# A change to a kernel

A Trainium2 kernel in Tile for eight cores. Each change is traced through the code before it is run; then its result is given, and at the end why.

## The inputs

From the reference program:

~~~python
D_MODEL = 2048
BATCH = 1
SEQ = 256
DEPTH = 2
HEAD_DIM = 128
N_HEADS = D_MODEL // HEAD_DIM
N_SB_HEADS = N_HEADS // 2
N_FOX_HEADS = N_HEADS - N_SB_HEADS
Q_BLOCK = 128
POOL_WINDOWS = (2, 4, 8, 16)
N_POOL_GROUPS = len(POOL_WINDOWS)
POOL_GROUP = D_MODEL // N_POOL_GROUPS
D_FF = ((int(8 * D_MODEL / 3) + 255) // 256) * 256
CONV_WIDTH = 3
N_MOD = 6
EPS = 1e-6
N_ATTN_LAYERS = (DEPTH + 1) // 2
N_POOL_LAYERS = DEPTH // 2
kernel_name = "stickbreak_fox_pool_convffn_adaln"
_drawn_inputs = setup_float32
def setup_float32(seed: int = 0) -> dict:
    key = jax.random.key(0)
    ks = jax.random.split(key, 16)
    n = jax.random.normal
    D, F2 = D_MODEL, 2 * D_FF
    return {
        "x": n(ks[0], (BATCH, SEQ, D), jnp.float32),
        "c": n(ks[1], (BATCH, D), jnp.float32),
        "w_mod": n(ks[2], (DEPTH, D, N_MOD * D), jnp.float32) * (0.5 * D ** -0.5),
        "b_mod": n(ks[3], (DEPTH, N_MOD * D), jnp.float32) * 0.02,
        "norm_gain": 1.0 + 0.1 * n(ks[4], (DEPTH, 2, D), jnp.float32),
        "w_attn_in": n(ks[5], (N_ATTN_LAYERS, D, 3 * D + N_FOX_HEADS), jnp.float32) * D ** -0.5,
        "b_forget": jax.random.uniform(ks[6], (N_ATTN_LAYERS, N_FOX_HEADS), jnp.float32, 1.0, 4.0),
        "w_attn_out": n(ks[7], (N_ATTN_LAYERS, D, D), jnp.float32) * D ** -0.5,
        "w_pool": n(ks[8], (N_POOL_LAYERS, N_POOL_GROUPS, POOL_GROUP, POOL_GROUP), jnp.float32) * POOL_GROUP ** -0.5,
        "pool_scale": 1.0 + 0.1 * n(ks[9], (N_POOL_LAYERS, D), jnp.float32),
        "w_up": n(ks[10], (DEPTH, D, F2), jnp.float32) * D ** -0.5,
        "conv_w": n(ks[11], (DEPTH, CONV_WIDTH, F2), jnp.float32) * CONV_WIDTH ** -0.5,
        "conv_b": n(ks[12], (DEPTH, F2), jnp.float32) * 0.02,
        "w_down": n(ks[13], (DEPTH, D_FF, D), jnp.float32) * D_FF ** -0.5,
        "final_gain": 1.0 + 0.1 * n(ks[14], (D,), jnp.float32),
    }
def setup_float32(seed=0):
    import zlib
    import numpy as np
    out = dict(_drawn_inputs(seed))
    spreads = {}
    factors = {'conv_b': 7.199}
    for name, (base, spread) in spreads.items():
        noise = np.random.default_rng([zlib.crc32(name.encode()), seed]).standard_normal(out[name].shape)
        drawn = base * np.exp(spread * noise) if base else spread * noise
        out[name] = __import__('jax').numpy.asarray(drawn.astype(out[name].dtype))
    for name, factor in factors.items():
        out[name] = (out[name] * factor).astype(out[name].dtype)
    return out
def setup_inputs():
    return {k: jnp.asarray(v).astype(jnp.bfloat16) for k, v in setup_float32(0).items()}
~~~

## The kernel

This version passes the check below.

~~~python
import ml_dtypes
import numpy as np
from concourse import bass, mybir
F32 = mybir.dt.float32
BF = mybir.dt.bfloat16
ACT = mybir.ActivationFunctionType
OP = mybir.AluOpType
AX = mybir.AxisListType
GROUPS = [list(range(8))]
D = 2048
KT = 16
FF = 5632
HID = 704
C0 = 384
C1 = HID - C0
EPS = 1e-6
NEG = -1e30
DEPTH_IN_FLIGHT = 3
WM = 6
def input_shard_spec():
    eight = ("core_a", "core_b", "hbm")
    return {
        "x": (None, None, eight),
        "w_attn_out": (None, None, eight),
        "w_pool": (None, ("core_a", "core_b"), None, "hbm"),
        "w_down": (None, eight, None),
    }
def _tables():
    i = np.arange(128)
    bf = ml_dtypes.bfloat16
    common = np.zeros((128, 3, 128), np.float32)
    common[:, 0] = np.eye(128)
    common[:, 1] = np.where(i[:, None] >= i[None, :], NEG, 0.0)
    common[:, 2] = np.where(i[None, :] > i[:, None], NEG, 0.0)
    upper = np.where(i[:, None] >= i[None, :], -1.0, 0.0).astype(np.float32)
    band = np.zeros((8, 128, 3, 128), np.float32)
    per = np.zeros((8, 128, 8 + 256 + 128), np.float32)
    sel = np.zeros((8, 8, 256), np.float32)
    t = np.arange(256)
    for r in range(8):
        w = (2, 4, 8, 16)[r // 2]
        lag = i[None, :] - i[:, None]
        inside = ((lag >= 0) & (lag < w)).astype(np.float32)
        band[r, :, 0] = inside - np.diag(np.minimum(i + 1, w))
        band[r, :, 1] = inside - w * np.eye(128)
        band[r, :, 2] = ((lag + 128 >= 0) & (lag + 128 < w)).astype(np.float32)
        stick = 1.0 if r < 4 else 0.0
        per[r, :, 0] = 1.0 - stick
        per[r, :, 1] = 0.0 if r < 4 else NEG
        per[r, :, 2 + r // 2] = 1.0
        per[r, :, 8:264] = 1.0 / np.minimum(t + 1, w)
        per[r, :, 264:] = upper
        for h in range(2):
            sel[r, 2 * (r % 4) + h, h * 128 : h * 128 + 128] = 1.0
    return common.astype(bf), per, band.astype(bf), sel
def kernel(tc, ins, outs):
    nc = tc.nc
    out = outs[0]
    with (
        tc.sbuf_pool(name="cst", bufs=1) as cst,
        tc.sbuf_pool(name="wts", bufs=1) as wts,
        tc.sbuf_pool(name="tmp", bufs=2) as tmp,
        tc.psum_pool(name="psm", bufs=2) as psm,
        tc.manual_schedule(engines={mybir.EngineType.PE, mybir.EngineType.Activation, mybir.EngineType.DVE}),
    ):
        common_np, fl_np, band_np, sel_np = _tables()
        t_common = nc.inline_tensor(common_np, "t_common")
        t_fl = nc.inline_tensor(fl_np, "t_fl")
        t_band = nc.inline_tensor(band_np, "t_band")
        t_sel = nc.inline_tensor(sel_np, "t_sel")
        nc.scalar.preload_act_table_set("natural_log_exp_and_others")
        pid = nc.sync.partition_id()
        pid_a = nc.scalar.partition_id()
        pid_g = nc.gpsimd.partition_id()
        def ps(tag, dt=F32):
            tag = {"dn": "ms"}.get(tag, tag)
            bufs = 4
            return psm.tile([128, 512 if dt == F32 else 1024], dt, tag=tag, bufs=bufs, name=f"ps_{tag}")
        bulk = []
        def load(dst, src, behind=None):
            ins_ = nc.sync.dma_start(out=dst, in_=src)
            if behind is not None:
                tc.add_manual_dep(
                    ins_.ins,
                    behind.ins.name,
                    mybir.DependencyInfo(mybir.DependencyClass.Sync, mybir.DependencyReason.SCHED_ONLY),
                    reason="let the exchange go first",
                )
            bulk.append(ins_)
            if len(bulk) > DEPTH_IN_FLIGHT:
                tc.add_manual_dep(
                    ins_.ins,
                    bulk[-1 - DEPTH_IN_FLIGHT].ins.name,
                    mybir.DependencyInfo(mybir.DependencyClass.Sync, mybir.DependencyReason.SCHED_ONLY),
                    reason="pace",
                )
            return ins_
        w_mod = [ins["w_mod"][l].rearrange("(k p) c -> p k c", p=128) for l in range(2)]
        def load_mod(l, j):
            parts = []
            for q in range(2):
                w = wts.tile([128, 8, 256], BF, tag="wm", bufs=WM, name="wm")[:]
                load(w, w_mod[l][:, q * 8 : q * 8 + 8, bass.ds(pid * 256 + j * D, 256)])
                parts.append(w)
            return parts
        x_tok = cst.tile([128, 2, 256], BF, name="x_tok")
        nc.scalar.dma_start(out=x_tok[:], in_=ins["x"][0].rearrange("(b p) c -> p b c", p=128))
        common = cst.tile([128, 3, 128], BF, name="common")
        nc.scalar.dma_start(out=common[:], in_=t_common[:])
        c_rows = cst.tile([16, 128], BF, name="c_rows")
        nc.scalar.dma_start(out=c_rows[:], in_=ins["c"][0, :].rearrange("(k p) -> k p", p=128))
        vec_rows = cst.tile([16, 256], BF, name="vec_rows")
        late_rows = cst.tile([2, 256], BF, name="late_rows")
        own_a = pid_a * 256
        nc.scalar.dma_start(
            out=vec_rows[0:12, :], in_=ins["b_mod"].rearrange("l (j c) -> (l j) c", c=D)[:, bass.ds(own_a, 256)]
        )
        nc.scalar.dma_start(
            out=vec_rows[12:16, :], in_=ins["norm_gain"].rearrange("l n c -> (l n) c")[:, bass.ds(own_a, 256)]
        )
        ident = common[:, 0, :]
        mask_s = common[:, 1, :]
        mask_f = common[:, 2, :]
        wm01 = load_mod(0, 1)
        wm00 = load_mod(0, 0)
        mean_w = cst.tile([128, 1], BF, name="mean_w")
        nc.vector.memset(mean_w[:], 1.0 / D)
        ones8 = cst.tile([8, 128], F32, name="ones8")
        nc.vector.memset(ones8[:], 1.0)
        neg_ones = cst.tile([128, 128], F32, name="neg_ones")
        nc.vector.memset(neg_ones[:], -1.0)
        eps_t = cst.tile([128, 1], F32, name="eps_t")
        nc.vector.memset(eps_t[:], EPS)
        one_t = cst.tile([128, 1], F32, name="one_t")
        nc.vector.memset(one_t[:], 1.0)
        class Block:
            def __init__(self, bufs):
                self.cm = tc.collective(replica_groups=GROUPS, shared_outs=[b[:] for b in bufs], sems=len(bufs))
                self.cc = self.cm.__enter__()
                self.bufs = bufs
                self.n = 0
            def send(self, dst, src, **pattern):
                recv = self.cc.sems[self.n]
                buf = self.bufs[self.n]
                self.n += 1
                inc = self.cc.remote_dma_broadcast_einops(dst, src, remote_sem=recv, **pattern)
                self.cc.wait_inc(recv, inc, acquire=[dst])
                return dst
            def gather(self, src, width):
                flat = self.bufs[self.n][:, 0 : 8 * width]
                words = flat.bitcast(F32).rearrange("p (r f) -> p r f", r=8)
                self.send(words, src.bitcast(F32), repeat="R p f -> S p R f")
                return flat.rearrange("p (r f) -> p r f", r=8)
            def alltoall(self, src):
                g = self.bufs[self.n][:, 0:2048].rearrange("p (r f) -> p r f", r=8)
                return self.send(g, src, rearrange="R p S f -> S p R f")
            def close(self):
                assert self.n == len(self.bufs)
                self.cm.__exit__(None, None, None)
        def gx(n):
            return [tmp.tile([128, 8 * 264], BF, tag="gx", bufs=8, name=f"gx{i}") for i in range(n)]
        ss_all = cst.tile([128, 8, 2], F32, name="ss_all")
        blk = Block([ss_all, *gx(2)])
        ss = cst.tile([128, 2], F32, name="ss")
        for b in range(2):
            sq0 = tmp.tile([128, 256], F32, tag="ws", name="sq0", bufs=1)
            nc.scalar.activation(sq0[:], x_tok[:, b, :], ACT.Square, scale=float(D) ** -0.5, accum_out=ss[:, b : b + 1])
        blk.send(ss_all[:], ss[:], repeat="R p t -> S p R t")
        with tc.issue_after(blk.cc.last_trigger.ins):
            nc.gpsimd.dma_start(out=late_rows[0:1, :], in_=ins["pool_scale"][:, bass.ds(pid_g * 256, 256)])
            nc.gpsimd.dma_start(
                out=late_rows[1:2, :],
                in_=ins["final_gain"][bass.ds(pid_g * 256, 256)].rearrange("(o c) -> o c", o=1),
            )
            fl = cst.tile([128, 392], F32, name="fl")
            nc.gpsimd.dma_start(out=fl[:], in_=t_fl[bass.ds(pid_g, 1)].rearrange("a p f -> (a p) f"))
            sel = cst.tile([8, 256], F32, name="sel")
            nc.gpsimd.dma_start(out=sel[:], in_=t_sel[bass.ds(pid_g, 1)].rearrange("a p f -> (a p) f"))
            bfor = cst.tile([8, 1], BF, name="bfor")
            nc.gpsimd.dma_start(out=bfor[:], in_=ins["b_forget"][0, :].rearrange("(h o) -> h o", o=1))
            wf = cst.tile([128, KT, 8], BF, name="wf")
            nc.gpsimd.dma_start(
                out=wf[:], in_=ins["w_attn_in"][0][:, 3 * D : 3 * D + 8].rearrange("(k p) c -> p k c", p=128)
            )
            cv_rows = wts.tile([8, 2, HID], BF, tag="wmix", name="cv_rows")
            for src, row, n in ((ins["conv_w"].rearrange("l t c -> (l t) c"), 0, 6), (ins["conv_b"], 6, 2)):
                nc.gpsimd.dma_start(
                    out=cv_rows[row : row + n], in_=src.rearrange("a (s c) -> a s c", s=2)[:, :, bass.ds(pid_g * HID, HID)]
                )
        not_stick = fl[:, 0:1]
        stick_bias = fl[:, 1:2]
        inv_count = fl[:, 8:264]
        upper = fl[:, 264:392]
        x = cst.tile([128, 2, 256], F32, name="x")
        px = ps("ms", BF)
        for b in range(2):
            for k in range(2):
                nc.tensor.transpose(
                    px[:, k * 256 + b * 128 : k * 256 + b * 128 + 128], x_tok[:, b, k * 128 : k * 128 + 128], ident
                )
        nc.vector.tensor_copy(x[:], px[:, 0:512].rearrange("p (k t) -> p k t", k=2))
        pv = ps("ms", BF)
        nc.tensor.transpose(pv[:, 36:52], c_rows[:], ident[0:16, 0:16])
        cvec = cst.tile([128, 16], F32, name="cvec")
        nc.vector.tensor_copy(cvec[:], pv[:, 36:52])
        cond = cst.tile([128, 16], BF, name="cond")
        ce = tmp.tile([128, 16], F32, name="ce", bufs=1)
        nc.scalar.activation(ce[:], cvec[:], ACT.Exp, scale=-1.0)
        nc.vector.tensor_scalar(ce[:], ce[:], 1.0, None, OP.add)
        nc.vector.reciprocal(ce[:], ce[:])
        nc.vector.tensor_tensor(cond[:], cvec[:], ce[:], OP.mult)
        def columns(rows, n, name):
            pv2 = ps("ms", BF)
            for k in range(2):
                nc.tensor.transpose(pv2[:, k * n : k * n + n], rows[:, k * 128 : k * 128 + 128], ident[0:n, 0:n])
            v = cst.tile([128, 2, n], F32, name=name)
            nc.vector.tensor_copy(v[:], pv2[:, 0 : 2 * n].rearrange("p (k v) -> p k v", k=2))
            return v
        def do_mod(l, j, parts):
            pm = ps("ms")
            for mt in range(2):
                for k in range(KT):
                    nc.tensor.matmul(
                        pm[:, mt : mt + 1],
                        parts[k // 8][:, k % 8, mt * 128 : mt * 128 + 128],
                        cond[:, k : k + 1],
                        start=(k == 0),
                        stop=(k == KT - 1),
                    )
            if not vec_box:
                vec_box.append(columns(vec_rows, 16, "vec"))
            vec = vec_box[0]
            res = cst.tile([128, 2], F32, name=f"mod{l}{j}")
            nc.vector.tensor_tensor(res[:], pm[:, 0:2], vec[:, :, l * 6 + j], OP.add)
            return res
        def mod(l, j):
            return do_mod(l, j, load_mod(l, j))
        def gain_of(l, n, sc):
            vec = vec_box[0]
            res = cst.tile([128, 2], F32, name=f"gain{l}{n}")
            nc.vector.scalar_tensor_tensor(res[:], sc[:], 1.0, vec[:, :, 12 + l * 2 + n], OP.add, OP.mult)
            return res
        def minus(v, name):
            res = cst.tile([128, 2], F32, name=name)
            nc.vector.tensor_scalar(res[:], v[:], -1.0, None, OP.mult)
            return res
        def half_of(t, hf):
            return t[:, :, hf * 128 : hf * 128 + 128]
        big = wts.tile([128, 6 * D], BF, tag="shared", bufs=1, name="wqkv")
        wqkv = big[:].rearrange("p (j k c) -> p j k c", j=3, k=KT)
        w_in = ins["w_attn_in"][0].rearrange("(k p) c -> p k c", p=128)
        def load_qkv(j, behind=None):
            for q in range(2):
                load(
                    wqkv[:, j, q * 8 : q * 8 + 8, :],
                    w_in[:, q * 8 : q * 8 + 8, bass.ds(pid * 256 + j * D, 256)],
                    behind,
                )
        load_qkv(0)
        vec_box = []
        gain = gain_of(0, 0, do_mod(0, 1, wm01))
        sh = do_mod(0, 0, wm00)
        ssum = cst.tile([128, 2], F32, name="ssum0")
        nc.vector.tensor_reduce(ssum[:], ss_all[:].rearrange("p r t -> p t r"), axis=AX.X, op=OP.add)
        diag0 = tmp.tile([128, 2, 128], F32, tag="ws", name="diag0", bufs=1)
        for b in range(2):
            nc.vector.tensor_scalar(diag0[:, b, :], ident, ssum[:, b : b + 1], None, OP.mult)
        p2 = ps("ms")
        nc.tensor.matmul(p2[:, 0:256], neg_ones[:], diag0[:].rearrange("p b t -> p (b t)"), start=True, stop=True)
        rstd = cst.tile([128, 256], F32, name="rstd")
        nc.scalar.activation(rstd[:], p2[:, 0:256], ACT.Ln, bias=eps_t[:], scale=-1.0)
        nc.scalar.activation(rstd[:], rstd[:], ACT.Exp, scale=-0.5)
        xn = tmp.tile([128, 2, 256], F32, tag="spa", name="xn", bufs=1)
        nc.vector.tensor_tensor(xn[:], x[:], rstd[:].unsqueeze(1).to_broadcast([128, 2, 256]), OP.mult)
        hh = {}
        for hf in range(2):
            h = tmp.tile([128, 2, 128], BF, name="h")
            for k in range(2):
                last = nc.vector.tensor_scalar(
                    h[:, k, :], xn[:, k, hf * 128 : hf * 128 + 128], gain[:, k : k + 1], sh[:, k : k + 1], OP.mult, OP.add
                )
            g = blk.gather(h[:].rearrange("p k t -> p (k t)"), 256)
            hh[hf] = g.rearrange("p r (k t) -> p (r k) t", k=2)
        blk.close()
        load_qkv(1, last)
        load_qkv(2)
        wm02 = load_mod(0, 2)
        wm04 = load_mod(0, 4)
        k_sb = cst.tile([128, 2, 256], BF, name="k_sb")
        v_sb = cst.tile([128, 2, 256], BF, name="v_sb")
        neg_f = cst.tile([8, 256], F32, name="neg_f")
        bfor32 = cst.tile([8, 1], F32, name="bfor32")
        nc.vector.tensor_copy(bfor32[:], bfor[:])
        def softplus(dst, z, shape):
            a = tmp.tile(shape, F32, tag="spa", name=f"spa{shape[0]}", bufs=1)
            nc.scalar.activation(a[:], z, ACT.Abs)
            nc.scalar.activation(a[:], a[:], ACT.Exp, scale=-1.0)
            nc.scalar.activation(a[:], a[:], ACT.Ln, bias=one_t[0 : shape[0], :])
            nc.vector.scalar_tensor_tensor(dst, z, 0.0, a[:], OP.max, OP.add)
        blk = Block(gx(4))
        oo = {}
        def attention(hf):
            h = hh[hf]
            nk = hf + 1
            n = 2 * nk * 128
            nkk = nk * 128
            q_sb = tmp.tile([128, 2, 128], BF, name="q_sb")
            def project(j):
                pq = ps("up")
                for hd in range(2):
                    for k in range(KT):
                        nc.tensor.matmul(
                            pq[:, hd * 128 : hd * 128 + 128],
                            wqkv[:, j, k, hd * 128 : hd * 128 + 128],
                            h[:, k, :],
                            start=(k == 0),
                            stop=(k == KT - 1),
                        )
                return pq[:, 0:256].rearrange("p (h t) -> p h t", h=2)
            nc.scalar.activation(q_sb[:], project(0), ACT.Copy, scale=128.0**-0.5)
            yield
            pf = ps("ms")
            for k in range(KT):
                nc.tensor.matmul(pf[0:8, 0:128], wf[:, k, :], h[:, k, :], start=(k == 0), stop=(k == KT - 1))
            zn = tmp.tile([8, 128], F32, tag="y0", name="zn")
            nc.vector.tensor_scalar(zn[:], pf[0:8, 0:128], bfor32[:], -1.0, OP.add, OP.mult)
            spf = tmp.tile([8, 128], F32, tag="y1", name="spf")
            softplus(spf[:], zn[:], [8, 128])
            nc.vector.tensor_tensor_scan(
                neg_f[:, hf * 128 : hf * 128 + 128],
                ones8[:],
                spf[:],
                0.0 if hf == 0 else neg_f[:, 127:128],
                OP.mult,
                OP.add,
            )
            yield
            nc.vector.tensor_copy(half_of(k_sb, hf), project(1))
            yield
            pvv = ps("up")
            for k in range(KT):
                nc.tensor.matmul(
                    pvv[:, 0:256], h[:, k, :], wqkv[:, 2, k, :], start=(k == 0), stop=(k == KT - 1)
                )
            nc.vector.tensor_copy(v_sb[:, hf, :], pvv[:, 0:256])
            yield
            def scores(p, sp4):
                for hd in range(2):
                    for kb in range(nk):
                        dst = p[:, (hd * nk + kb) * 128 : (hd * nk + kb) * 128 + 128]
                        nc.tensor.matmul(
                            dst,
                            k_sb[:, hd, kb * 128 : kb * 128 + 128],
                            q_sb[:, hd, :],
                            start=True,
                            stop=(sp4 is None and kb < hf),
                        )
                        if kb == hf:
                            nc.tensor.matmul(dst, ident, mask_s, start=False, stop=(sp4 is None))
                        if sp4 is not None:
                            if kb + 1 < nk:
                                nc.tensor.matmul(dst, neg_ones[:], sp4[:, hd, kb + 1, :], start=False, stop=False)
                            nc.tensor.matmul(dst, upper[:], sp4[:, hd, kb, :], start=False, stop=True)
            zs = ps("ms")
            scores(zs, None)
            lg = ps("ms")
            for hd in range(2):
                dst = lg[:, hd * nkk : hd * nkk + nkk]
                nc.tensor.matmul(dst, q_sb[:, hd, :], k_sb[:, hd, 0:nkk], start=True, stop=False)
                nc.tensor.matmul(dst, sel[:, hd * 128 : hd * 128 + 128], neg_f[:, 0:nkk], start=False, stop=False)
                nc.tensor.matmul(dst[:, hf * 128 : hf * 128 + 128], ident, mask_f, start=False, stop=True)
            mx = tmp.tile([128, 2], F32, name="mx")
            nc.vector.tensor_reduce(mx[:], lg[:, 0:n].rearrange("p (h k) -> p h k", h=2), axis=AX.X, op=OP.max)
            nc.vector.tensor_scalar(mx[:], mx[:], -1.0, None, OP.mult)
            sp = tmp.tile([128, n], F32, tag="part", name=f"sp{hf}")
            softplus(sp[:], zs[:, 0:n], [128, n])
            pe = tmp.tile([128, n], F32, tag="part", name=f"pe{hf}")
            sm = tmp.tile([128, 2], F32, name="sm")
            for hd in range(2):
                nc.scalar.activation(
                    pe[:, hd * nkk : hd * nkk + nkk],
                    lg[:, hd * nkk : hd * nkk + nkk],
                    ACT.Exp,
                    bias=mx[:, hd : hd + 1],
                    accum_out=sm[:, hd : hd + 1],
                )
            nc.vector.reciprocal(sm[:], sm[:])
            nc.vector.tensor_scalar(sm[:], sm[:], not_stick, None, OP.mult)
            pn = tmp.tile([128, n], BF, tag="pn", name=f"pn{hf}", bufs=1)
            for hd in range(2):
                nc.vector.tensor_scalar(
                    pn[:, hd * nkk : hd * nkk + nkk], pe[:, hd * nkk : hd * nkk + nkk], sm[:, hd : hd + 1], None, OP.mult
                )
            yield
            zr = ps("ms")
            scores(zr, sp[:].rearrange("p (h b t) -> p h b t", h=2, b=nk))
            ws = tmp.tile([128, n], BF, tag="ws", name=f"ws{hf}", bufs=1)
            nc.scalar.activation(ws[:], zr[:, 0:n], ACT.Exp, bias=stick_bias)
            yield
            pt = ps("ms", BF)
            for i in range(2 * nk):
                nc.tensor.transpose(pt[:, i * 128 : i * 128 + 128], pn[:, i * 128 : i * 128 + 128], ident)
            wfx = tmp.tile([128, n], BF, tag="wfx", name=f"wfx{hf}", bufs=1)
            nc.vector.tensor_copy(wfx[:], pt[:, 0:n])
            yield
            po = ps("up")
            for hd in range(2):
                dst = po[:, hd * 128 : hd * 128 + 128]
                mm = [(w, kb) for w in (ws, wfx) for kb in range(nk)]
                for i, (w, kb) in enumerate(mm):
                    nc.tensor.matmul(
                        dst,
                        v_sb[:, kb, hd * 128 : hd * 128 + 128],
                        w[:, (hd * nk + kb) * 128 : (hd * nk + kb) * 128 + 128],
                        start=(i == 0),
                        stop=(i == len(mm) - 1),
                    )
            o = tmp.tile([128, 256], BF, name="o")
            nc.vector.tensor_copy(o[:], po[:, 0:256])
            oo[hf] = blk.gather(o[:], 256).rearrange("p r (k t) -> p (r k) t", k=2)
        def step(gen, n=1):
            for _ in range(n):
                next(gen, None)
        qa, qb = attention(0), attention(1)
        step(qa)
        step(qb)
        step(qa)
        step(qb)
        step(qa)
        step(qb)
        step(qa, 2)
        step(qb, 2)
        step(qa)
        g1 = do_mod(0, 2, wm02)
        wm03 = load_mod(0, 3)
        wo = wts.tile([128, KT, 256], BF, tag="wo", name="wo")
        w_out = ins["w_attn_out"][0].rearrange("(k p) c -> p k c", p=128)
        for q in range(2):
            load(wo[:, q * 8 : q * 8 + 8, :], w_out[:, q * 8 : q * 8 + 8, :])
        step(qa)
        late = columns(late_rows, 2, "late")
        cv_mix = cst.tile([8, 128], BF, name="cv_mix")
        for s in range(2):
            nc.vector.tensor_copy(cv_mix[:, s * 64 : s * 64 + 64], cv_rows[:, s, 640:704])
        pc = ps("ms", BF)
        for mt in range(11):
            row = cv_rows[:, mt // 5, mt % 5 * 128 : mt % 5 * 128 + 128] if mt < 10 else cv_mix[:]
            nc.tensor.transpose(pc[:, mt * 8 : mt * 8 + 8], row, ident[0:8, 0:8])
        cvv = cst.tile([128, 88], F32, name="cvv")
        nc.vector.tensor_copy(cvv[:], pc[:, 0:88])
        cv3 = cvv[:].rearrange("p (m v) -> p m v", v=8)
        nws = cst.tile([128, 2, 11], F32, name="nws")
        for l in range(2):
            nc.vector.scalar_tensor_tensor(
                nws[:, l, :], cv3[:, :, l * 3], -1.0, cv3[:, :, l * 3 + 1], OP.mult, OP.subtract
            )
            nc.vector.tensor_tensor(nws[:, l, :], nws[:, l, :], cv3[:, :, l * 3 + 2], OP.subtract)
        step(qa)
        step(qb, 3)
        def tap(l, t, mt):
            c = mt * 8 + (l * 3 + t if t < 3 else 6 + l)
            return cvv[:, c : c + 1]
        def residual(hf, p, g):
            for k in range(2):
                xv = x[:, k, hf * 128 : hf * 128 + 128]
                nc.vector.scalar_tensor_tensor(xv, p[:, k * 128 : k * 128 + 128], g[:, k : k + 1], xv, OP.mult, OP.add)
        def squares(hf):
            sq = tmp.tile([128, 2, 128], BF, name="sq")
            nc.scalar.activation(sq[:], half_of(x, hf), ACT.Square)
            return sq
        def mean_square(sq):
            p1 = ps("ms")
            for k in range(2):
                nc.tensor.matmul(p1[:, 0:1], sq[:, k, :], mean_w[:], start=(k == 0), stop=(k == 1))
            return p1[:, 0:1]
        halo = {}
        def send_norm(hf, gain, width, front=None):
            w = 2 * width + 2
            sq = squares(hf)
            pay = tmp.tile([128, 264], BF, name="payload", bufs=3)
            for k in range(2):
                nc.vector.tensor_scalar(
                    pay[:, k * width + width - 128 : k * width + width],
                    x[:, k, hf * 128 : hf * 128 + 128],
                    gain[:, k : k + 1],
                    None,
                    OP.mult,
                )
            if front is not None:
                v = pay[:, 0:260].rearrange("p (k t) -> p k t", k=2)
                nc.vector.tensor_copy(v[:, :, 0:2], front)
                halo[hf] = v[:, :, 128:130]
            yield
            nc.vector.tensor_copy(pay[:, 2 * width : w].bitcast(F32), mean_square(sq))
            yield blk.gather(pay[:, 0:w], w), w
        def sum_squares(g, w):
            g32 = g.rearrange("p r f -> p (r f)").bitcast(F32).rearrange("p (r f) -> p r f", r=8)
            s = tmp.tile([128, 1], F32, name="ssum")
            nc.vector.tensor_reduce(
                s[:], g32[:, :, w // 2 - 1 : w // 2].rearrange("p r f -> p (r f)"), axis=AX.X, op=OP.add
            )
            return s
        rs = {}
        def send_ffn(hf, gain, nsh):
            front = halo[0] if hf else nsh[:].unsqueeze(2).to_broadcast([128, 2, 2])
            yield from send_norm(hf, gain, 130, front)
        def recv_ffn(l, hf, g, w):
            if hf == 0:
                rs[l] = tmp.tile([128, 258], F32, name="rs", bufs=1)
                nc.vector.memset(rs[l][:, 0:2], 1.0)
            s = sum_squares(g, w)
            diag = tmp.tile([128, 128], F32, name="diag", bufs=1)
            nc.vector.tensor_scalar(diag[:], ident, s[:], None, OP.mult)
            p = ps("ms")
            nc.tensor.matmul(p[:, 0:128], neg_ones[:], diag[:], start=True, stop=True)
            r = rs[l][:, 2 + hf * 128 : 130 + hf * 128]
            nc.scalar.activation(r, p[:, 0:128], ACT.Ln, bias=eps_t[:], scale=-1.0)
            nc.scalar.activation(r, r, ACT.Exp, scale=-0.5)
        def own_view(g):
            return lambda k: g[:, k // 2, (k % 2) * 130 : (k % 2) * 130 + 130]
        def load_up(l, c):
            w = ins["w_up"][l].rearrange("(k p) c -> p k c", p=128)
            lo, n = ((0, C0), (C0, C1))[c]
            ts = []
            for b in range(2):
                t = wts.tile([128, 16 * n], BF, tag=f"wup{c}", bufs=2, name="wup")
                t = t[:].rearrange("p (k s c) -> p k s c", k=8, s=2)
                for q in range(2):
                    for s in range(2):
                        k = b * 8 + q * 4
                        load(
                            t[:, q * 4 : q * 4 + 4, s, :],
                            w[:, k : k + 4, bass.ds(pid * HID + s * FF + lo, n)],
                        )
                ts.append(t)
            return ts
        def mix_up(chunks):
            mix = wts.tile([128, KT, 128], BF, tag="wmix", bufs=1, name="wmix")
            for b in range(2):
                for s in range(2):
                    nc.vector.tensor_copy(
                        mix[:, b * 8 : b * 8 + 8, s * 64 : s * 64 + 64], chunks[1][b][:, :, s, 256:320]
                    )
            chunks.append(mix)
        def load_down(l, tag):
            t = wts.tile([128, 6 * D], BF, tag=tag, bufs=1, name="wdn")
            v = t[:].rearrange("p (k c) -> p k c", k=6)
            nc.vector.memset(v[64:128, 5, :], 0.0)
            src = ins["w_down"][l]
            for g in range(4):
                c = slice(g * 512, g * 512 + 512)
                load(v[:, 0:5, c], src[0:640, c].rearrange("(k p) c -> p k c", p=128))
                if g == 0:
                    load(v[0:64, 5, :], src[640:704, :])
            return v
        cbias = cst.tile([128, 2, 11], F32, name="cbias")
        def up_proj(hf, h, w, cv, act):
            def mm(dst, lhs):
                for k in range(KT):
                    nc.tensor.matmul(dst, lhs(k), h(k), start=(k == 0), stop=(k == KT - 1))
            def cols(s, mt):
                c, lo = (0, mt * 128) if mt < 3 else (1, mt * 128 - C0)
                return lambda k: w[c][k // 8][:, k % 8, s, lo : lo + 128]
            scale = rs[cv][:, hf * 128 : hf * 128 + 130]
            def project(lhs):
                p = ps("up")
                mm(p[:, 0:130], lhs)
                return p
            def conv(p, mt, name, between=lambda: None):
                u = tmp.tile([128, 130], F32, name="u")
                nc.vector.tensor_tensor(u[:], p[:, 0:130], scale, OP.mult)
                y = tmp.tile([128, 128], F32, name=name)
                bias = cbias[:, cv, mt : mt + 1]
                if hf == 0:
                    nc.vector.scalar_tensor_tensor(
                        bias, u[:, 0:1], nws[:, cv, mt : mt + 1], tap(cv, 3, mt), OP.mult, OP.add
                    )
                nc.scalar.activation(y[:], u[:, 2:130], ACT.Identity, bias=bias, scale=tap(cv, 2, mt))
                between()
                nc.vector.scalar_tensor_tensor(y[:], u[:, 1:129], tap(cv, 1, mt), y[:], OP.mult, OP.add)
                nc.vector.scalar_tensor_tensor(y[:], u[:, 0:128], tap(cv, 0, mt), y[:], OP.mult, OP.add)
                return y
            class Unit:
                def __init__(self, mt=None, n=0, yg=None):
                    self.mt, self.n, self.yg = mt, n, yg
                def gate(self):
                    n = self.n
                    self.e = tmp.tile([128, 128], F32, name="sig")[0:n, :]
                    nc.scalar.activation(self.e, self.yg, ACT.Exp, scale=-1.0)
                    nc.scalar.activation(self.e, self.e, ACT.Ln, bias=one_t[0:n, :])
                    nc.scalar.activation(self.e, self.e, ACT.Exp, scale=-1.0)
                def times(self):
                    if self.n:
                        nc.vector.tensor_tensor(self.e, self.e, self.yg, OP.mult)
                def store(self):
                    if self.n:
                        nc.vector.tensor_tensor(act[0 : self.n, self.mt, :], self.ya, self.e, OP.mult)
                        self.n = 0
            last = Unit()
            for mt in (0, 1, 2, 3, 5, 4):
                if mt == 5:
                    y = conv(project(lambda k: w[2][:, k, :]), 10, "y0", last.times)
                    last.store()
                    yg = tmp.tile([64, 128], F32, name="yg64", bufs=1)
                    nc.scalar.copy(yg[:], y[64:128, :])
                    last = Unit(5, 64, yg[:])
                    last.gate()
                    last.ya = y[0:64, :]
                else:
                    yg = conv(project(cols(1, mt)), 5 + mt, "y1", last.times)
                    last.store()
                    if mt == 2 and hf == 0:
                        mix_up(w)
                    yield
                    p = project(cols(0, mt))
                    now = Unit(mt, 128, yg[:])
                    now.gate()
                    now.ya = conv(p, mt, "y0")[:]
                    last = now
                yield
            last.times()
            last.store()
        def down_proj(act, w, lead):
            part = tmp.tile([128, KT, 128], BF, tag="part", name="part")
            order = (0, 1, 2, 3, 5, 4)
            def mm(p, m, ks):
                i = m % 4
                for k in ks:
                    nc.tensor.matmul(
                        p[:, i * 128 : i * 128 + 128],
                        w[:, k, m * 128 : m * 128 + 128],
                        act[:, k, :],
                        start=(k == order[0]),
                        stop=(k == order[-1]),
                    )
            banks = [ps("dn") for _ in range(lead)]
            for g in range(lead):
                mm(banks[g], g * 4, order[:-1])
            for g in range(lead):
                mm(banks[g], g * 4, order[-1:])
            for g in range(4):
                if g >= lead:
                    banks.append(ps("dn"))
                    mm(banks[g], g * 4, order)
                p = banks[g]
                for i in range(1, 4):
                    mm(p, g * 4 + i, order)
                view = part[:, g * 4 : g * 4 + 4, :].rearrange("p m t -> p (m t)")
                if g == 3:
                    nc.scalar.copy(view[:, 0:256], p[:, 0:256])
                    nc.vector.tensor_copy(view[:, 256:512], p[:, 256:512])
                elif g % 2 == 0:
                    nc.scalar.copy(view, p[:])
                else:
                    nc.vector.tensor_copy(view, p[:])
                if g < 3:
                    yield
            yield blk.alltoall(part[:].rearrange("p (s k) t -> p s (k t)", k=2))
        def reduce_own(rcv):
            p = ps("ms")
            for r in range(8):
                nc.tensor.matmul(p[:, 0:256], ident, rcv[:, r, :], start=(r == 0), stop=(r == 7))
            return p
        def weave(main, side):
            result = None
            for i, got in enumerate(main):
                result = got
                for gen in side.get(i, ()):
                    next(gen, None)
            return result
        def once(fn):
            fn()
            yield
        def up_act(hf, h, wup, cv, side):
            act = tmp.tile([128, 6, 128], BF, name="act")
            nc.gpsimd.memset(act[64:128, 5, :], 0.0)
            weave(up_proj(hf, h, wup, cv, act), side)
            return act
        def attn_out(hf):
            p = ps("dn")
            for mt in range(2):
                for k in range(KT):
                    nc.tensor.matmul(
                        p[:, mt * 128 : mt * 128 + 128],
                        wo[:, k, mt * 128 : mt * 128 + 128],
                        oo[hf][:, k, :],
                        start=(k == 0),
                        stop=(k == KT - 1),
                    )
            residual(hf, p, g1)
        wup0 = [load_up(0, 0), load_up(0, 1)]
        wdn0 = load_down(0, "wd0")
        wm05 = load_mod(0, 5)
        wm11 = load_mod(1, 1)
        wm12 = load_mod(1, 2)
        wpc = wts.tile([128, 4, 256], BF, name="wpc")
        load(wpc[:], ins["w_pool"][0, 0].rearrange("(k p) c -> p k c", p=128))
        band = cst.tile([128, 3, 128], BF, name="band")
        nc.gpsimd.dma_start(out=band[:], in_=t_band[bass.ds(pid_g, 1)].rearrange("a p b f -> (a p) b f"))
        h0 = {}
        attn_out(0)
        gain2 = gain_of(0, 1, do_mod(0, 4, wm04))
        nsh2 = minus(do_mod(0, 3, wm03), "nsh2")
        f0a = send_ffn(0, gain2, nsh2)
        next(f0a)
        h0[0] = next(f0a)
        attn_out(1)
        f0b = send_ffn(1, gain2, nsh2)
        next(f0b)
        h0[1] = next(f0b)
        blk.close()
        wpool = wts.tile([128, 4, 1024], BF, tag="wo", name="wpool")
        wpool_v = wpool[:].rearrange("p g (k c) -> p (g k) c", k=4)
        def build_pool():
            for g in range(4):
                nc.vector.tensor_scalar(
                    wpool[:, g, :], wpc[:].rearrange("p k c -> p (k c)"), fl[:, 2 + g : 3 + g], None, OP.mult
                )
        p_tok = cst.tile([128, 2, 256], BF, name="p_tok")
        h1 = {}
        rcv = {}
        mods = {}
        def between(hf):
            residual(hf, reduce_own(rcv[hf]), mods["g2"])
            sent = send_norm(hf, mods["gainp"], 128)
            next(sent)
            yield
            g, w = next(sent)
            yield
            if hf == 0:
                build_pool()
            s = sum_squares(g, w)
            nc.scalar.activation(s[:], s[:], ACT.Ln, bias=eps_t[:])
            nc.scalar.activation(s[:], s[:], ACT.Exp, scale=-0.5)
            p = ps("dn")
            for k in range(KT):
                nc.tensor.matmul(
                    p[:, 0:256],
                    g[:, k // 2, (k % 2) * 128 : (k % 2) * 128 + 128],
                    wpool_v[:, k, :],
                    start=(k == 0),
                    stop=(k == KT - 1),
                )
            nc.scalar.activation(p_tok[:, hf, :], p[:, 0:256], ACT.Copy, scale=s[:])
            yield
            pd = ps("ms")
            for k in range(2):
                dst = pd[:, k * 128 : k * 128 + 128]
                ch = slice(k * 128, k * 128 + 128)
                if hf == 1:
                    nc.tensor.matmul(dst, p_tok[:, 0, ch], band[:, 2, :], start=True, stop=False)
                nc.tensor.matmul(dst, p_tok[:, hf, ch], band[:, hf, :], start=(hf == 0), stop=True)
            d = tmp.tile([128, 256], F32, tag="ws", name="d", bufs=1)
            nc.vector.tensor_tensor(
                d[:].rearrange("p (k t) -> p k t", k=2),
                pd[:, 0:256].rearrange("p (k t) -> p k t", k=2),
                inv_count[:, hf * 128 : hf * 128 + 128].unsqueeze(1).to_broadcast([128, 2, 128]),
                OP.mult,
            )
            residual(hf, d, mods["gp"])
            sent = send_ffn(hf, mods["gain3"], mods["nsh3"])
            next(sent)
            yield
            h1[hf] = next(sent)
            yield
        parts = {}
        def mod05():
            mods["g2"] = do_mod(0, 5, wm05)
            parts["14"] = load_mod(1, 4)
        def mod11():
            mods["gainp"] = gain_of(1, 0, do_mod(1, 1, wm11))
            parts["13"] = load_mod(1, 3)
        def mod12():
            mods["gp"] = cst.tile([128, 2], F32, name="gp")
            nc.vector.tensor_tensor(mods["gp"][:], do_mod(1, 2, wm12)[:], late[:, :, 0], OP.mult)
        def mod14():
            mods["gain3"] = gain_of(1, 1, do_mod(1, 4, parts["14"]))
        def mod13():
            mods["nsh3"] = minus(do_mod(1, 3, parts["13"]), "nsh3")
        def mod15():
            mods["g4"] = do_mod(1, 5, parts["15"])
        wup1 = []
        def up1_first():
            wup1.append(load_up(1, 0))
        blk = Block(gx(6))
        recv_ffn(0, 0, *h0[0])
        act = up_act(0, own_view(h0[0][0]), wup0, 0, {10: [once(mod05)]})
        rcv[0] = weave(
            down_proj(act, wdn0, 2), {0: [once(mod11)], 2: [once(lambda: recv_ffn(0, 1, *h0[1]))]}
        )
        ga = between(0)
        act = up_act(
            1,
            own_view(h0[1][0]),
            wup0,
            0,
            {
                0: [once(mod12)],
                5: [once(up1_first), ga],
                6: [once(mod14)],
                7: [ga],
                9: [once(mod13)],
                10: [ga],
            },
        )
        wup1.append(load_up(1, 1))
        wdn1 = load_down(1, "shared")
        rcv[1] = weave(down_proj(act, wdn0, 4), {0: [ga], 1: [ga]})
        parts["15"] = load_mod(1, 5)
        gb = between(1)
        recv_ffn(1, 0, *h1[0])
        act = up_act(0, own_view(h1[0][0]), wup1, 1, {0: [gb], 2: [gb], 7: [gb], 8: [gb], 10: [gb]})
        blk.close()
        blk = Block(gx(4))
        def finish(hf):
            residual(hf, reduce_own(rcv[hf]), mods["g4"])
            sq = squares(hf)
            xf = tmp.tile([128, 2, 128], BF, name="xf", bufs=1)
            for k in range(2):
                nc.vector.tensor_scalar(
                    xf[:, k, :], x[:, k, hf * 128 : hf * 128 + 128], late[:, k, 1:2], None, OP.mult
                )
            yield
            ms = mean_square(sq)
            pt = ps("ms", BF)
            for k in range(2):
                nc.tensor.transpose(pt[:, k * 128 : k * 128 + 128], xf[:, k, :], ident)
            pay = tmp.tile([128, 264], BF, name="payload", bufs=3)
            nc.vector.tensor_copy(pay[:, 256:258].bitcast(F32), ms)
            nc.vector.tensor_copy(pay[:, 0:256], pt[:, 0:256])
            g = blk.gather(pay[:, 0:258], 258)
            yield
            s = sum_squares(g, 258)
            nc.scalar.activation(s[:], s[:], ACT.Ln, bias=eps_t[:])
            nc.scalar.activation(s[:], s[:], ACT.Exp, scale=-0.5)
            res = tmp.tile([128, 8, 256], BF, tag="part", name="res")
            nc.vector.tensor_scalar(res[:, 0:5, :], g[:, 0:5, 0:256], s[:], None, OP.mult)
            nc.scalar.activation(res[:, 5:8, :], g[:, 5:8, 0:256], ACT.Copy, scale=s[:])
            nc.sync.dma_start(out=out[0, hf * 128 : hf * 128 + 128, :], in_=res[:].rearrange("p r f -> p (r f)"))
            yield
        rcv[0] = weave(down_proj(act, wdn1, 2), {2: [once(lambda: recv_ffn(1, 1, *h1[1]))]})
        fa = finish(0)
        act = up_act(1, own_view(h1[1][0]), wup1, 1, {3: [once(mod15)], 4: [fa], 6: [fa]})
        rcv[1] = weave(down_proj(act, wdn1, 4), {1: [fa]})
        fb = finish(1)
        step(fb, 3)
        blk.close()
~~~

## The check

Each version is built for the chip and then run in the instruction-level simulator with its race detector on. The run must end, and the outputs must be finite and agree with the reference within bounds. A version can fail by a data race, a semaphore race, a deadlock, NaN or inf, wrong values, a read of memory that it has not written, or a refusal by the build. The simulator fills memory that was never written with NaN and refuses most reads of bytes that still belong to an earlier tile. Tile gives a tile its slot at its first write; tiles of one tag take their slots in the order in which the code first writes them, while other ready work may be reordered; a deadlock over slots is found when the kernel is built.

## Change 1, to the kernel above

~~~diff
--- before.py
+++ after.py
@@ -562,64 +562,102 @@
                 c, lo = (0, mt * 128) if mt < 3 else (1, mt * 128 - C0)
                 return lambda k: w[c][k // 8][:, k % 8, s, lo : lo + 128]
             scale = rs[cv][:, hf * 128 : hf * 128 + 130]
-            def project(lhs):
-                p = ps("up")
-                mm(p[:, 0:130], lhs)
-                return p
-            def conv(p, mt, name, between=lambda: None):
-                u = tmp.tile([128, 130], F32, name="u")
-                nc.vector.tensor_tensor(u[:], p[:, 0:130], scale, OP.mult)
-                y = tmp.tile([128, 128], F32, name=name)
-                bias = cbias[:, cv, mt : mt + 1]
-                if hf == 0:
-                    nc.vector.scalar_tensor_tensor(
-                        bias, u[:, 0:1], nws[:, cv, mt : mt + 1], tap(cv, 3, mt), OP.mult, OP.add
+            class Unit:
+                def __init__(self, mt):
+                    self.mt = mt
+                    self.n = 64 if mt == 5 else 128
+                    self.tiles = (10,) if mt == 5 else (5 + mt, mt)
+                    self.p = ps("up")
+                    self.u = tmp.tile([128, 2, 130], F32, name="u")
+                    self.y = tmp.tile([128, 2, 128], F32, name="y")
+                def norm(self, lo, hi):
+                    src = self.p[:, lo * 130 : hi * 130].rearrange("p (s t) -> p s t", t=130)
+                    nc.vector.tensor_tensor(
+                        self.u[:, lo:hi, :], src, scale.unsqueeze(1).to_broadcast([128, hi - lo, 130]), OP.mult
                     )
-                nc.scalar.activation(y[:], u[:, 2:130], ACT.Identity, bias=bias, scale=tap(cv, 2, mt))
-                between()
-                nc.vector.scalar_tensor_tensor(y[:], u[:, 1:129], tap(cv, 1, mt), y[:], OP.mult, OP.add)
-                nc.vector.scalar_tensor_tensor(y[:], u[:, 0:128], tap(cv, 0, mt), y[:], OP.mult, OP.add)
-                return y
-            class Unit:
-                def __init__(self, mt=None, n=0, yg=None):
-                    self.mt, self.n, self.yg = mt, n, yg
+                    for i in range(lo, hi):
+                        mt = self.tiles[i]
+                        if hf == 0:
+                            nc.vector.scalar_tensor_tensor(
+                                cbias[:, cv, mt : mt + 1],
+                                self.u[:, i, 0:1],
+                                nws[:, cv, mt : mt + 1],
+                                tap(cv, 3, mt),
+                                OP.mult,
+                                OP.add,
+                            )
+                def newest(self, lo, hi):
+                    for i in range(lo, hi):
+                        mt = self.tiles[i]
+                        nc.scalar.activation(
+                            self.y[:, i, :],
+                            self.u[:, i, 2:130],
+                            ACT.Identity,
+                            bias=cbias[:, cv, mt : mt + 1],
+                            scale=tap(cv, 2, mt),
+                        )
+                def older(self, lo, hi):
+                    for t in (1, 0):
+                        for i in range(lo, hi):
+                            y = self.y[:, i, :]
+                            nc.vector.scalar_tensor_tensor(
+                                y, self.u[:, i, t : t + 128], tap(cv, t, self.tiles[i]), y, OP.mult, OP.add
+                            )
                 def gate(self):
                     n = self.n
+                    if self.mt == 5:
+                        yg = tmp.tile([64, 128], F32, name="yg64", bufs=1)
+                        nc.scalar.copy(yg[:], self.y[64:128, 0, :])
+                        self.yg, self.ya = yg[:], self.y[0:64, 0, :]
+                    else:
+                        self.yg, self.ya = self.y[:, 0, :], self.y[:, 1, :]
                     self.e = tmp.tile([128, 128], F32, name="sig")[0:n, :]
                     nc.scalar.activation(self.e, self.yg, ACT.Exp, scale=-1.0)
                     nc.scalar.activation(self.e, self.e, ACT.Ln, bias=one_t[0:n, :])
                     nc.scalar.activation(self.e, self.e, ACT.Exp, scale=-1.0)
-                def times(self):
-                    if self.n:
-                        nc.vector.tensor_tensor(self.e, self.e, self.yg, OP.mult)
-                def store(self):
-                    if self.n:
-                        nc.vector.tensor_tensor(act[0 : self.n, self.mt, :], self.ya, self.e, OP.mult)
-                        self.n = 0
-            last = Unit()
-            for mt in (0, 1, 2, 3, 5, 4):
+                def product(self):
+                    nc.vector.tensor_tensor(self.e, self.e, self.yg, OP.mult)
+                    nc.vector.tensor_tensor(act[0 : self.n, self.mt, :], self.ya, self.e, OP.mult)
+            def behind(units):
+                if units:
+                    one = units[-1]
+                    one.older(0, len(one.tiles))
+                    one.gate()
+                if units[1:]:
+                    units[-2].product()
+            units = []
+            for mt in (0, 1, 2, 3, 5):
+                one = Unit(mt)
+                behind(units)
+                if mt == 3 and hf == 0:
+                    mix_up(w)
                 if mt == 5:
-                    y = conv(project(lambda k: w[2][:, k, :]), 10, "y0", last.times)
-                    last.store()
-                    yg = tmp.tile([64, 128], F32, name="yg64", bufs=1)
-                    nc.scalar.copy(yg[:], y[64:128, :])
-                    last = Unit(5, 64, yg[:])
-                    last.gate()
-                    last.ya = y[0:64, :]
+                    mm(one.p[:, 0:130], lambda k: w[2][:, k, :])
                 else:
-                    yg = conv(project(cols(1, mt)), 5 + mt, "y1", last.times)
-                    last.store()
-                    if mt == 2 and hf == 0:
-                        mix_up(w)
+                    mm(one.p[:, 0:130], cols(1, mt))
                     yield
-                    p = project(cols(0, mt))
-                    now = Unit(mt, 128, yg[:])
-                    now.gate()
-                    now.ya = conv(p, mt, "y0")[:]
-                    last = now
+                    mm(one.p[:, 130:260], cols(0, mt))
+                units.append(one)
+                one.norm(0, len(one.tiles))
+                one.newest(0, len(one.tiles))
                 yield
-            last.times()
-            last.store()
+            one = Unit(4)
+            behind(units)
+            mm(one.p[:, 0:130], cols(1, 4))
+            yield
+            one.norm(0, 1)
+            one.newest(0, 1)
+            units[-1].product()
+            q = ps("up")
+            mm(q[:, 130:260], cols(0, 4))
+            one.older(0, 1)
+            one.p = q
+            one.norm(1, 2)
+            one.newest(1, 2)
+            one.gate()
+            one.older(1, 2)
+            one.product()
+            yield
         def down_proj(act, w, lead):
             part = tmp.tile([128, KT, 128], BF, tag="part", name="part")
             order = (0, 1, 2, 3, 5, 4)
~~~

### Trace

1. Hunk by hunk (there is one).
- `project` and `conv` go. Each `Unit` now owns one `ps("up")` bank, which for mt 0 to 3 holds two 130-column groups.
- `u` grows from [128,130] to [128,2,130] F32. A new `y` tile of [128,2,128] F32 replaces the `y0` and `y1` tiles of the convolution. All use `tmp`, whose default is `bufs=2`.
- Scaling is one `tensor_tensor` over up to 260 PSUM columns with a broadcast `scale`.
- Gating and product trail by one and two units. `mix_up` moves to the start of mt 3. Unit 4 uses a second bank, `q`.

2. PSUM banks. Do two groups in one bank harm each other? Unit 0 runs 16 matmuls into `p[:, 0:130]` with start and stop, then 16 into `130:260`. The second start clears written-bits over the bank, but the Trainium skill's PSUM page says that only bits are cleared, not data, and the first group is already complete. The span is 260*4 = 1040 B of 2048. "up" has four banks and "ms"/"dn" four: eight in all, unchanged. Harmless.

3. Unit 4. `norm(0, 1)` reads `one.p[:, 0:130]`; the second group goes to `q[:, 130:260]`; then `one.p = q` and `norm(1, 2)` reads `q[:, 130:260]`. Source and writer agree, and the `q` matmuls do not share a bank with the first read. Both slices match `lo * 130 : hi * 130`.

4. Slot rotation, two slots each for `u`, `y` and `sig`.
- mt 0: `behind([])` does nothing; `norm` writes u slot 0 and `newest` writes y slot 0.
- mt 1: `behind` runs `older` and `gate` for unit 0 (sig slot 0); unit 1 takes u1 and y1.
- mt 2: `behind` runs `older` and `gate` for unit 1 (sig slot 1), then `units[-2].product()` finishes unit 0. Unit 2 then reuses u0 and y0, whose last readers were written earlier.
- mt 5: `behind` finishes unit 2 and gates unit 3; the single group fills half 0 of u and y.
- Unit 4: `behind` gates unit 5 and finishes unit 3. `norm(0, 1)` takes unit 3's slots. `units[-1].product()` finishes unit 5 before unit 4's gate takes its next sig slot.
No allocation waits on a release written later.

5. Bytes before reads. Is half 1 of unit 5 read unwritten? `len(one.tiles)` is 1, so `norm`, `newest` and `older` stop at half 0. `gate` reads `y[64:128, 0, :]`, while `ya` is `y[0:64, 0, :]`. For mt 0 to 4, tiles `(5 + mt, mt)` put gate columns in half 0 and value columns in half 1, matching `cols(1, mt)` and `cols(0, mt)`. `cbias` is written inside `norm` for hf 0 before `newest` reads it. `w[2]` is appended by `mix_up` at mt 3, before mt 5 uses it.

6. Yields: mt 0 to 3 give eight, mt 5 gives one, unit 4 gives two: indices 0 to 10, as the `side` dictionaries expect. The conv tap order is 2, 1, 0, as before. Operands: `tensor_tensor` takes one PSUM input and one broadcast SBUF input, both fp32; the Trainium skill's PSUM page bars only a second PSUM tensor. The arithmetic holds.

7. Does SBUF still have space? `y0` and `y1` keep their slots because `zn` and `spf` still use `tag="y0"` and `tag="y1"`, [8,128] F32, 512 B per partition. So nothing is returned there. Growth with 32-byte padding: u from 2*544 to 2*1056, plus 1024; y adds 2*1024 = 2048. Total growth is 3072 B. The pools are heavy, so the sum follows.

8. `wts`: wm 6*4096 = 24576; shared 24576; wup0 2*12288 = 24576; wd0 24576; wup1 2*10240 = 20480; wmix 4096; wo 8192; wpc 2048. Sum 133120.

9. `cst`:
- x_tok 1024, common 768, c_rows 256, vec_rows 512, late_rows 512, ones8 512, neg_ones 512: 4096.
- fl 1568, sel 1024, wf 256, x 2048: 4896.
- rstd, k_sb, v_sb, neg_f and p_tok at 1024 each: 5120.
- band 768, cv_mix 256, cvv 352, nws 96, cbias 96, vec 128, ss_all 64, cvec 64: 1824.
- Single 32-byte slots: mean_w, eps_t, one_t, ss, bfor, cond, late, ssum0, bfor32, gp (10), eleven mod tiles, four gains, two nsh: 27*32 = 864.
Sum 16800.

10. `tmp` after the change:
- gx 8*4224 = 33792; part 2*4096 = 8192; act 2*1536 = 3072.
- u 2112, y 2048, spa 2048, payload 3*544 = 1632, rs 1056.
- h, q_sb, y0, y1, o, sq, sig at 1024 each: 7168.
- ws, pn, wfx at 1024 each: 3072.
- diag, yg64, xf at 512 each: 1536.
- ce 64, mx and sm 128, ssum 64: 256.
Sum 65984.

11. Total: 133120 + 16800 + 65984 = 215904 B per partition. The Trainium skill's SBUF page gives about 208 KiB usable after the descriptor scratch, 212992 B. The new version is 2912 B over. The earlier version totals 212832 B, 160 B under, which agrees with its having been built. Does padding decide it? Dropping all rounding saves about 0.9 KiB, still roughly 2 KiB over. All three pools stay open together, so no slot is shared across them.

12. Weighing. Order, slots, PSUM use and values close by steps 2 to 6. The space total does not: the doubled `u` and the new `y` meet a partition with about 160 B spare, while `y0` and `y1` stay reserved. That would be met at build, on every schedule. The remaining doubt is the exact capacity behind "about 208 KiB". The forecast is a refusal for lack of SBUF space.

Verdict before the run: the build refuses it (chance of passing: 13 in 100).

### Result

The version was refused by the build.

~~~text
ValueError: Not enough space for pool "tmp" with 64.4375 kb per partition, max_allocated=0 in MemoryType.SB. There was 61.4375 kb per partition left
Pool allocated at kernel.py:70
~~~

## Trying a fix

Steps 7 to 11 found this: step 10's 65984 B for pool "tmp" is the message's 64.4375 kb, against 61.4375 kb left. The change's 3072 B must return: `zn`/`spf` joining tag `y` frees 2048 B, `sq` sharing the finished `q_sb` slots frees 1024 B.

~~~diff
--- before.py
+++ after.py
@@ -323,7 +323,7 @@
             for k in range(KT):
                 nc.tensor.matmul(pf[0:8, 0:128], wf[:, k, :], h[:, k, :], start=(k == 0), stop=(k == KT - 1))
-            zn = tmp.tile([8, 128], F32, tag="y0", name="zn")
+            zn = tmp.tile([8, 128], F32, tag="y", name="zn")
             nc.vector.tensor_scalar(zn[:], pf[0:8, 0:128], bfor32[:], -1.0, OP.add, OP.mult)
-            spf = tmp.tile([8, 128], F32, tag="y1", name="spf")
+            spf = tmp.tile([8, 128], F32, tag="y", name="spf")
             softplus(spf[:], zn[:], [8, 128])
             nc.vector.tensor_tensor_scan(
@@ -466,5 +466,5 @@
                 nc.vector.scalar_tensor_tensor(xv, p[:, k * 128 : k * 128 + 128], g[:, k : k + 1], xv, OP.mult, OP.add)
         def squares(hf):
-            sq = tmp.tile([128, 2, 128], BF, name="sq")
+            sq = tmp.tile([128, 2, 128], BF, tag="q_sb", name="sq")
             nc.scalar.activation(sq[:], half_of(x, hf), ACT.Square)
             return sq
~~~

The `tmp` total falls to 62912 B, exactly 61.4375 kb, the room reported and the size before the change. Each `zn` and `spf` is last read within its own step, before the second tile after it is written. Every `q_sb` reader is written before the first `sq`. No slot wait points forward. The fit has no margin, and a fault in the paired units could still show; steps 2 to 6 speak against one. Chance of passing: 90 in 100.

The patched version passed the check.

The run confirms that the pool fits and that the shared slots bring no deadlock, race or wrong value in the simulator; the patched version was not run on a chip. The patch cures the shortage for the check and keeps the whole change. It gives up separate slots: the second `zn` now waits for the first one's last read, and `sq` for the readers of `q_sb`. `zn` could equally join tag `u`. No run tested either hunk group alone.

## Why change 1 failed

Tiles of one tag share its slots, each as large as the tag's largest padded tile, and a pool needs the sum over its tags of slots times that size. The rule comes from the language, and the build applies it. Before the change the same sum filled the room exactly: the convolution tiles held `y0` and `y1` in common with `zn` and `spf`, so those tags cost nothing extra. After the change `u` needs 1024 B more and the new tag `y` 2048 B, while `zn` and `spf` alone keep `y0` and `y1` at their old size, so `tmp` needs 65984 B where 62912 B are left.

On a chip. The build refuses this version, so no program exists and nothing reaches a chip.

The trace in hindsight. The forecast was right for the right cause. Steps 7 and 10 decided it, and both hold: the growth, and the `tmp` total that the message prints.

Step 11 is false in two figures. "2912 B over": the message gives 65984 less 62912, which is 3072 B. "160 B under": the old `tmp` was 62912 B, equal to the space left, so nothing was spare. Step 12 repeats that with "about 160 B spare". The capacity of 212992 B was the page's approximate figure; 62912 plus the trace's 149920 B for `cst` and `wts`, a count that the message does not print, gives 212832 B.

The message settles how much space was left for `tmp`, and the patched version passed at exactly that total by count. The capacity of the whole partition still rests on the trace's count of `cst` and `wts`. The refused build did not test steps 2 to 6; the pass of the patched version, which keeps the new units unchanged, bears out their conclusions on order, slots, PSUM use and values.

To carry over. When a change enlarges or adds tiles in a nearly full pool, add up slots times padded size per tag, and check whether a retired tile's tag is still held by another user before counting its bytes as freed.
